# A change to a kernel

A Trainium2 kernel in raw Bass. Each change is traced through the code before it is run; then its result is given, and at the end why.

## The inputs

From the reference program:

~~~python
D_MODEL = 1024
BATCH = 1
SEQ = 512
DEPTH = 1
CHUNK = 64
QBLOCK = 128
PEER_BLOCK = 128
D_MIX = D_MODEL
SSD_WIDTH = D_MIX // 2
SSD_HEAD_DIM = 64
SSD_HEADS = SSD_WIDTH // SSD_HEAD_DIM
SSD_GROUPS = 2
SSD_HPG = SSD_HEADS // SSD_GROUPS
SSD_STATE = 128
SSD_CONV = 4
SSD_CONV_CH = SSD_WIDTH + 2 * SSD_GROUPS * SSD_STATE
DIFF_WIDTH = D_MIX - SSD_WIDTH
DIFF_HEAD_DIM = 64
DIFF_HEADS = DIFF_WIDTH // (2 * DIFF_HEAD_DIM)
ROPE_THETA = 10000.0
IN_WIDTH = SSD_WIDTH + SSD_CONV_CH + SSD_HEADS + 3 * DIFF_WIDTH
PEER_HEADS = 8
PEER_NKEYS = 128
PEER_EXPERTS = PEER_NKEYS * PEER_NKEYS
PEER_TOPK = 16
PEER_QDIM = 256
PEER_HALF = PEER_QDIM // 2
PLE_DIM = 256
EPS = 1e-6
kernel_name = "hybrid_ssd_diffattn_peer_block"
~~~

The reference program's inputs, by name, type and shape:

~~~text
x: float32 [1, 512, 1024]
p: float32 [1, 1, 512, 256]
positions: int32 [1, 512]
norm_mix_g: float32 [1, 1024]
w_in: float32 [1, 1024, 3080]
conv_w: float32 [1, 4, 1024]
conv_b: float32 [1, 1024]
dt_bias: float32 [1, 8]
a_log: float32 [1, 8]
d_skip: float32 [1, 8]
ssd_norm_g: float32 [1, 512]
q_norm_g: float32 [1, 64]
k_norm_g: float32 [1, 64]
lam_vecs: float32 [1, 4, 64]
diff_norm_g: float32 [1, 128]
w_out: float32 [1, 1024, 1024]
norm_ffn_g: float32 [1, 1024]
peer_wq: float32 [1, 1024, 2048]
peer_k1: float32 [1, 128, 128]
peer_k2: float32 [1, 128, 128]
peer_u: float32 [1, 16384, 1024]
peer_v: float32 [1, 16384, 1024]
ple_proj: float32 [1, 256, 1024]
ple_norm_g: float32 [1, 1024]
ple_gate_norm_g: float32 [1, 1024]
ple_gate_w: float32 [1, 1024, 1024]
~~~

## The kernel

This version passes the check below. Parts that the changes do not touch are left out, as marked.

~~~python
import math
from contextlib import ExitStack
import numpy as np
import concourse.bass as bass
from concourse import mybir
F32 = mybir.dt.float32
F32R = mybir.dt.float32r
I32 = mybir.dt.int32
U32 = mybir.dt.uint32
ALU = mybir.AluOpType
ACT = mybir.ActivationFunctionType
AX = mybir.AxisListType
P = 128
T = 512
D = 1024
TB = T // P
DC = D // P
HD = 64
SSD_H, SSD_G, SSD_N, SSD_W = 8, 2, 128, 512
HPG = SSD_H // SSD_G
TAPS = 4
DIFF_H = 4
CHUNK = 64
XBC_C = 1024 // P
PH, NK, TOPK = 8, 128, 16
LISTS = 2 * PH
# ... lines 27 to 30 left out
PLE = 256
PC = PLE // P
EPS = 1e-6
LAM_INIT = 0.2
# ... lines 35 to 41 left out
K_ID, K_TRI, K_NEG, K_IOTA, K_URO, K_NRO, K_INV = 0, 128, 256, 384, 512, 640, 704
K_END = 736
R_DTB, R_ALOG, R_DSK, R_QG, R_KG, R_LAM, R_DG, R_SG = 0, 8, 16, 24, 88, 152, 408, 536
R_END = 1048
C_MIX, C_FFN, C_GATE, C_CW, C_CB = 0, 8, 16, 24, 56
C_END = 64
UR = 4
GT = 32
KB = 1024
STEP_TOK = 8
LOOP_A = 72
EXP_AT, TURN_AT = 64, 68
FIRST_GATHER = 12
# ... lines 55 to 60 stand in the diff
        eng.wait_ge(sem, value)
class Line:
    def __init__(self, eng, sem):
        self.eng, self.sem, self.count, self.last = eng, sem, {}, None
    def did(self, ins, sem=None):
        sem = sem or self.sem
        n = self.count[id(sem)] = self.count.get(id(sem), 0) + 1
        ins.then_inc(sem, 1)
        self.last = (sem, n)
    def settle(self):
        self.eng.wait_ge(*self.last)
def col(ap, i):
    return ap[:, i:i + 1]
def spread_last(ap, n):
    return ap.unsqueeze(len(ap.shape)).to_broadcast([*ap.shape, n])
class Semaphores:
    def __init__(self, nc):
        self.nc, self.all = nc, []
# ... lines 79 to 81 left out
    def free(self):
        self.nc.clear_and_free_semaphores(self.all)
# ... lines 84 to 120 stand in the diff
    return last
def turn_blocks(pe, bank, name, made, per_block, src, ident):
    outs = {}
    def turn(t, c):
        if c not in outs:
            outs[c] = bank.take(pe, name, c)
        return pe.transpose(outs[c][:, t * P:(t + 1) * P], src(t, c), ident)
    for half in range(2):
        for t in range(TB - 1):
            pe.wait_ge(made, per_block * (t + 1))
            for c in range(half * DC // 2, (half + 1) * DC // 2):
                turn(t, c)
    pe.wait_ge(made, per_block * TB)
    for c in range(DC):
        turn(TB - 1, c).then_inc(bank.done, 1)
def mixer_tiles():
    out = []
# ... lines 138 to 144 stand in the diff
            out.insert(-2 * TB + 1, (("dt", 0), "dtraw_done", 1))
    for t in range(TB):
# ... lines 147 to 159 left out
    units = TB * DIFF_H
    scores_of = lambda i: [(("s", i, c), "probs_ready", 2 * i + c + 1) for c in range(2)]
    out += scores_of(0)
    for i in range(units + 2):
# ... lines 164 to 166 left out
            out += [(("aT", i - 1), "attnT_ready", i)]
        if 0 <= i - 2:
# ... lines 169 to 176 stand in the diff
    out += [(("pq", f), "qT_ready", f + 1) for f in range(LISTS)]
    out += [(("ps", i), "scores_ready", i + 1) for i in range(TB * LISTS // 4)]
    return out
class Banks:
    def __init__(self, psum, tiles, sems, done, order=range(8), skip=0):
        self.psum, self.sems, self.done, self.order, self.skip = psum, sems, done, list(order), skip
        self.index = {name: n for n, (name, _, _) in enumerate(tiles)}
        self.frees = [(s, v) for _, s, v in tiles]
        self.n = psum.shape[1]
    def at(self, *name):
        return self.psum[:, self.order[self.index[name] % self.n], :]
    def take(self, pe, *name):
        i = self.index[name] - self.n
        if i >= 0:
            s, v = self.frees[i]
            pe.wait_ge(self.sems[s], v)
        return self.at(*name)
    def filled(self, eng, *name):
        eng.wait_ge(self.done, self.index[name] + 1 - self.skip)
        return self.at(*name)
def mixer_and_retrieval(nc, shared, io, h_dram, e_dram):
    h = shared["h"]
    con, cols = shared["con"], shared["cols"]
# ... lines 200 to 210 stand in the diff
                 "qksq_ready", "qkms_ready", "qkroot_ready", "qk_ready", "xbc_ready", "abs_ready", "edt_ready",
# ... lines 212 to 223 stand in the diff
        rows = sb("m_rows", [P, R_END])
        qx_at = nc.sbuf_base
        nT_hi = sb("m_nT_hi", [P, DC, T], F32R)
# ... lines 227 to 236 stand in the diff
        v = at("m_v", [P, TB, 512], 8)
        xs = at("m_xs", [P, TB, SSD_W], 16)
        btok = at("m_btok", [P, TB, SSD_G * SSD_N], 24)
# ... lines 240 to 245 stand in the diff
        posi = sb("m_posi", [P, TB], I32)
        small = sb("m_small", [P, 64])
        ropeA = sb("m_ropeA", [P, 2, 512])
        ropeB = sb("m_ropeB", [P, 2, 512])
        dtT = ropeB[0:SSD_H, 0, :]
        qn = sb("m_qn", [P, TB, 2, 512])
# ... lines 252 to 254 left out
        e_junk = dec[:, 1, :, :].rearrange("p a b -> p (a b)")
# ... lines 256 to 266 left out
        ident = con[:, K_ID:K_ID + P]
# ... lines 268 to 274 stand in the diff
        X_DT, X_NA, X_DA, X_NCS, X_ECS, X_A, X_B, X_C = range(8)
        a_rate = small[:, 16:24]
        lam = small[:, 24:30]
        qT = lambda hh: qkT[:, hh, :]
        kT = lambda hh: qkT[:, DIFF_H + hh, :]
        units = [(b, hh) for b in range(TB) for hh in range(DIFF_H)]
# ... lines 281 to 310 stand in the diff
            for t in range(TB):
                sp.dma_start(h_dram[t], h[:, t, :]).then_inc(sem["h_stored"], 16)
            for n in range(2, LISTS // 2):
                weights.load(sp, N_Q + n, io["w_q"][n])
# ... lines 315 to 336 stand in the diff
            out = bank.take(pe, "dtT", 0)
# ... lines 338 to 347 left out
                        pe.wait_ge(sem["dtT_ready"], 1)
# ... lines 349 to 365 left out
            for t in range(TB):
                tok = slice(t * P, (t + 1) * P)
# ... lines 368 to 377 left out
                for g in range(SSD_G):
                    last = pe.matmul(out[:, g * P:(g + 1) * P], xbcT[:, 4 + g, tok], xbcT[:, 6 + g, tok], start=True, stop=True)
                tile_done(last)
# ... lines 381 to 387 stand in the diff
                for hh in range(SSD_H):
# ... lines 389 to 403 left out
                if t == 1:
                    pe.wait_ge(sem["qk_ready"], 4 * TB)
                    for i in range(2 * DIFF_H):
                        out = bank.take(pe, "qkT", i)
                        which, hh = i // DIFF_H, i % DIFF_H
# ... lines 409 to 411 left out
            pe.wait_ge(sem["qkT_ready"], 2 * DIFF_H)
            pe.wait_ge(sem["v_ready"], 2 * TB)
            def score_unit(i):
                b, hh = units[i]
                kend = (b + 1) * P
                pair = [bank.take(pe, "s", i, c) for c in range(2)]
# ... lines 418 to 423 stand in the diff
                    score_unit(i + 1)
                if 0 <= i - 1 < len(units):
                    b, hh = units[i - 1]
# ... lines 427 to 431 left out
                if 0 <= i - 2:
                    b, hh = units[i - 2]
# ... lines 434 to 438 left out
                if i < PC:
                    pe.wait_ge(sem["p_loaded"], 16)
                    out = bank.take(pe, "pT", i)
# ... lines 442 to 463 stand in the diff
                out = bank.take(pe, "pq", f)
# ... lines 465 to 471 stand in the diff
                t, f0 = i // 4, (i % 4) * 4
# ... lines 473 to 475 left out
                tile_done(last)
# ... lines 477 to 488 stand in the diff
            act.wait_ge(sem["sine_asked"], 1)
            me.did(act.activation(ang[:, 3, :, :], ang[:, 0, :, :], ACT.Sin, scale=0.5), sem["sine_ready"])
            me.did(act.activation(ang[:, 4, :, :], ang[:, 0, :, :], ACT.Sin), sem["sine_ready"])
# ... lines 492 to 497 stand in the diff
            def square_qk(i):
# ... lines 499 to 501 left out
                me.did(act.activation(sqj[:, 0:256], src, ACT.Square), sem["qksq_ready"])
# ... lines 503 to 507 left out
                act.wait_ge(sem["conv_done"], c + 1)
# ... lines 509 to 514 left out
                me.did(act.copy(v[:, t, half * 256:(half + 1) * 256], src), sem["v_ready"])
            for t in range(TB):
                src = bank.filled(act, "xsT", t)
                me.did(act.copy(xs[:, t, :], src), sem["xs_ready"])
                src = bank.filled(act, "bT", t)
                me.did(act.copy(btok[:, t, :], src[:, 0:SSD_G * SSD_N]), sem["btok_ready"])
            for t in range(TB):
                act.wait_ge(sem["ncs_ready"], t + 1)
                me.did(act.activation(dts[:, X_ECS, t, :], dts[:, X_NCS, t, :], ACT.Exp, scale=-1.0), sem["ecs_ready"])
                for g in range(SSD_G):
# ... lines 525 to 530 left out
                    for r in range(HPG):
                        hh = g * HPG + r
# ... lines 533 to 537 left out
                    me.did(act.copy(zs[:, t, half * 256:(half + 1) * 256], src), sem["z_copied"])
                if t == 1:
                    for i in range(2 * DIFF_H):
                        src = bank.filled(act, "qkT", i)
                        if i < DIFF_H:
                            me.did(act.activation(qkT[:, i, :], src, ACT.Copy, scale=HD ** -0.5), sem["qkT_ready"])
                        else:
                            me.did(act.copy(qkT[:, i, :], src), sem["qkT_ready"])
# ... lines 546 to 552 stand in the diff
                    for c in range(2):
# ... lines 554 to 557 left out
                        me.did(act.activation(prob[:, i % 2, c, 0:kend], src[:, 0:kend], ACT.Exp, bias=red[:, i % 8, c:c + 1],
                                              accum_out=red[:, i % 8, 4 + c:5 + c]), sem["probs_ready"])
                if 0 <= i - 1 < len(units):
                    b, hh = units[i - 1]
                    src = bank.filled(act, "aT", i - 1)
                    if i - 1 >= 2:
                        act.wait_ge(sem["pe_tile"], bank.index[("o", i - 3)] + 1)
                    me.did(act.copy(attnT[:, (i - 1) % 2, 0:b + 1, :], src[:, 0:(b + 1) * P].rearrange("p (k q) -> p k q", q=P)),
                           sem["attnT_ready"])
                if 0 <= i - 2:
                    b, hh = units[i - 2]
                    src = bank.filled(act, "o", i - 2)
# ... lines 570 to 589 stand in the diff
                me.did(act.activation(xn(t)[:, n * 256:(n + 1) * 256], h[:, t, n * 256:(n + 1) * 256], ACT.Square, accum_out=hsq[:, t, n:n + 1]), sem["hsq_ready"])
                if n == 3:
                    act.wait_ge(sem["hms_ready"], t + 1)
                    me.did(act.activation(hst[:, 2, t:t + 1], hst[:, 1, t:t + 1], ACT.Sqrt), sem["hroot_ready"])
# ... lines 594 to 600 stand in the diff
        @block.vector
        def _(dve):
            me = Line(dve, sem["dve_line"])
# ... lines 604 to 625 stand in the diff
            step(dve.tensor_tensor(A0, inv, spread_last(posf[:, :], 32), ALU.mult))
# ... lines 627 to 654 left out
                         sem["conv_done"] if k == 0 else None)
# ... lines 656 to 658 left out
            step(dve.tensor_tensor(DT(X_DT), src[:, 0:32].rearrange("p (t n) -> p t n", t=TB), bias, ALU.add), sem["dtraw_done"])
# ... lines 660 to 677 left out
            for i in range(4 * TB):
                w, half, t = i // (2 * TB), i // TB % 2, i % TB
                src = bank.filled(dve, "qk"[w], half * TB + t)[:, 0:256]
                dve.wait_ge(sem["qksq_ready"], i + 1)
# ... lines 682 to 688 stand in the diff
                for side in range(2):
# ... lines 690 to 696 stand in the diff
                                       ra.rearrange("p (h d) -> p h d", d=HD), spread_last(qks[:, 3, i, :], HD), ALU.mult), sem["qk_ready"])
            h8 = lambda ap: ap.rearrange("p (h d) -> p h d", d=HD)
            for t in range(TB):
                src = bank.filled(dve, "cs", t)
                step(dve.tensor_scalar(dts[:, X_NCS, t, :], src[:, 0:SSD_H], -1.0, None, ALU.mult), sem["ncs_ready"])
                dve.wait_ge(sem["xs_ready"], t + 1)
# ... lines 703 to 732 left out
                dve.wait_ge(sem["z_ready"], t + 1)
# ... lines 734 to 747 left out
            def combine(i):
                b, hh = units[i]
# ... lines 750 to 758 left out
            def square_outputs(b):
                dve.wait_ge(sem["o_ready"], DIFF_H * (b + 1))
                for hh in range(DIFF_H):
                    o = qn[:, b, 0, hh * P:(hh + 1) * P]
# ... lines 763 to 768 stand in the diff
                if i >= 1:
# ... lines 770 to 799 stand in the diff
                    src = bank.filled(dve, "h", n * TB + t)[:, 0:256]
                    hv = h[:, t, n * 256:(n + 1) * 256]
                    me.did(dve.tensor_tensor(hv, hv, src, ALU.add), sem["h_ready"])
                    if n == 3:
                        dve.wait_ge(sem["hsq_ready"], n * TB + t + 1)
                        step(dve.tensor_reduce(hst[:, 0, t:t + 1], hsq[:, t, :], AX.X, ALU.add))
                        step(dve.tensor_scalar(hst[:, 1, t:t + 1], hst[:, 0, t:t + 1], 1.0 / D, EPS, ALU.mult, ALU.add), sem["hms_ready"])
# ... lines 807 to 812 stand in the diff
                                                ALU.mult, ALU.subtract), sem["hn_ready"])
            dve.wait_ge(sem["gain_loaded"], 16)
            dve.wait_ge(sem["h_stored"], 16 * TB)
            me.did(dve.tensor_tensor(h[:, TB - 1, :], xn(0), gain, ALU.mult), sem["row_ready"])
# ... lines 817 to 821 left out
def experts_and_embedding(nc, shared, io, act_dram, gate_dram, h_dram, e_dram, out):
    con, hn_hi, hn_lo, scores, h = (shared[k] for k in ("con", "hn_hi", "hn_lo", "scores", "h"))
# ... lines 824 to 831 left out
    new_sem = Semaphores(nc)
    with ExitStack() as ctx:
        sb = lambda n, s, d=F32: ctx.enter_context(nc.sbuf_tensor(n, s, d))
        S = lambda n: new_sem("s_" + n)
        ring = lambda n, k: [S(f"{n}{i}") for i in range(k)]
        tile_loaded, hi_ready, lo_ready, tile_used, act_ready, act_stored = (
            ring(n, UR) for n in ("tile_loaded", "hi_ready", "lo_ready", "tile_used", "act_ready", "act_stored"))
# ... lines 839 to 847 left out
        psum = ctx.enter_context(nc.psum_tensor("s_psum", [P, 8, 512], F32))
# ... lines 849 to 856 left out
        rows = [h[:, s, :] for s in range(TB - 1)] + [more_rows[:, s, :] for s in range(U_RING - (TB - 1))]
        raw_at = nc.sbuf_base
        raw = sb("s_raw", [P, UR, D])
        hi = sb("s_hi", [P, UR, D], F32R)
        lo_at = nc.sbuf_base
        lo = sb("s_lo", [P, UR, D], F32R)
# ... lines 863 to 873 left out
        cut = {}
        at = 0
# ... lines 876 to 878 left out
        for name, bank, at_col, n in (("left", 2, 0, PAIRS), ("leftf", 2, PAIRS, PAIRS), ("cand0", 3, 0, PH * CAND),
                                      ("cand1", 6, 0, PH * CAND), ("cid", 7, 0, PH * CAND), ("posf", 2, 2 * PAIRS, PAIRS)):
# ... lines 881 to 887 left out
        posf, left, leftf = (cut[n].rearrange("p (h k) -> p h k", h=PH) for n in ("posf", "left", "leftf"))
# ... lines 889 to 906 left out
        at = lambda name, shape, offset, dtype=F32: nc.alloc_sbuf_tensor_at(name, shape, dtype, offset=offset)
        W = [P, DC, Weights.WIDTH]
# ... lines 909 to 921 left out
        cols, e_rstd = shared["cols"], shared["e_rstd"]
        E = lambda n: new_sem("e_" + n)
        sem = {n: E(n) for n in ("sq_ready", "ms_ready", "root_ready", "xn_ready", "high_ready", "nT_ready", "gate_ready", "added",
                                 "stored", "pe_tile", "e_loaded", "gain_loaded", "out_done", "dve_line")}
# ... lines 926 to 929 left out
        bank = Banks(psum, tiles, sem, sem["pe_tile"], order=(4, 5, 2, 3, 6, 7, 0, 1), skip=8)
        v_rows = io["v_t"].rearrange("i p d -> (i p) d")
        ident, iota = con[:, K_ID:K_ID + P], con[:, K_IOTA:K_IOTA + P]
# ... lines 933 to 1098 left out
                                   made=(sem["nT_ready"], 0) if n == t == 0 else None)
# ... lines 1100 to 1168 left out
                act.wait_ge(sem["ms_ready"], t + 1)
                act.activation(st[:, 2, t, 0:1], st[:, 1, t, 0:1], ACT.Sqrt).then_inc(sem["root_ready"], 1)
# ... lines 1171 to 1178 left out
                act.activation(nT_hi[:, c, :], src, ACT.Copy, scale=col(cols, C_GATE + c)).then_inc(sem["high_ready"], 1)
# ... lines 1180 to 1288 left out
            def step(ins):
                nonlocal done
                ins.then_inc(dve_line, 1)
                done += 1
                dve.wait_ge(dve_line, done)
# ... lines 1294 to 1369 left out
            def step(ins, s=None):
                me.did(ins, s)
                me.settle()
# ... lines 1373 to 1375 left out
                step(dve.tensor_scalar(st[:, 1, t, 0:1], st[:, 0, t, 0:1], 1.0 / D, EPS, ALU.mult, ALU.add), sem["ms_ready"])
                dve.wait_ge(sem["root_ready"], t + 1)
# ... lines 1378 to 1394 left out
                dve.wait_ge(sem["high_ready"], c + 1)
                me.did(dve.scalar_tensor_tensor(nT_lo[:, c, :], bank.at("nT", c), col(cols, C_GATE + c), nT_hi[:, c, :].bitcast(F32),
                                                ALU.mult, ALU.subtract), sem["nT_ready"])
            dve.wait_ge(sem["e_loaded"], 16)
            dve.wait_ge(sem["gain_loaded"], 16)
# ... lines 1400 to 1407 left out
def block_kernel(nc, io, out):
# ... lines 1409 to 1412 left out
    with ExitStack() as ctx:
        sb = lambda c, n, s, d=F32: c.enter_context(nc.sbuf_tensor(n, s, d))
        shared = {"h": sb(ctx, "h", [P, TB, D]), "con": sb(ctx, "con", [P, K_END]), "cols": sb(ctx, "cols", [P, C_END]),
                  "e_rstd": sb(ctx, "e_rstd", [P, 2 * TB])}
# ... lines 1417 to 1423 left out
    con = np.zeros((P, K_END), np.float32)
# ... lines 1425 to 1444 left out
    w_in = one["w_in"]
    z0, x0, t0, q0 = 0, SSD_W, SSD_W + 1024, SSD_W + 1024 + SSD_H
    cut = [w_in[:, x0:x0 + 1024], w_in[:, q0:q0 + 512], w_in[:, q0 + 512:q0 + 1024], w_in[:, q0 + 1024:q0 + 1536], w_in[:, z0:z0 + 512]]
# ... lines 1448 to 1456 left out
        "w_in": weight_tiles(np.concatenate(cut, axis=1)),
        "w_dt": by_feature(w_in[:, t0:q0]),
        "w_out": weight_tiles(one["w_out"]),
# ... lines 1460 to 1471 left out
    io = {k[3:]: nc.dram_tensor(k, v.shape, mybir.dt.from_np(v.dtype), kind="ExternalInput").ap() for k, v in arrays.items()}
# ... lines 1473 to 1476 left out
~~~

## The check

Each version is built for the chip and then run in the instruction-level simulator with its race detector on. The run must end, and the outputs must be finite and agree with the reference within bounds. A version can fail by a data race, a semaphore race, a deadlock, NaN or inf, wrong values, a read of memory that it has not written, or a refusal by the build. The simulator fills memory that was never written with NaN and refuses most reads of bytes that still belong to an earlier tile.

## Change 1, to the kernel above

~~~diff
--- before.py
+++ after.py
@@ -55,6 +55,8 @@
 DT = T - P
 U_RING = 4
 DOTS_1, DOTS_T, DOTS_J = 3, 16, 12
+SSD_ROOT_AT = 6
+PIN_AT = (2, 3)
 DOT_AT = (1, 2, 3, 4, 5, 6, 8, 9, 11, 12, 14, 16, 17, 19, 20, 22)
 def reached(eng, sem, value):
     if not (isinstance(value, int) and value <= 0):
@@ -84,37 +86,58 @@
         self.nc.all_engine_barrier()
 class Weights:
     WIDTH = 256
-    def __init__(self, sb, new_sem, tag, count, raw=None, hi=None, lo=None):
-        self.count = count
+    PIECE = 2
+    def __init__(self, sb, new_sem, tag, count, raw=None, hi=None, lo=None, first_in_pieces=False):
+        self.count, self.pieces = count, DC // self.PIECE if first_in_pieces else 1
         ring = lambda name, dtype: [t[:, i, :, :] for t in [sb(f"{tag}_w_{name}", [P, 2, DC, self.WIDTH], dtype)] for i in range(2)]
         self.raw = raw or ring("raw", F32)
         self.hi = hi or ring("hi", F32R)
         self.lo = lo or ring("lo", F32R)
         self.loaded, self.hi_ready, self.lo_ready, self.used = (
             [new_sem(f"{tag}_w_{n}{i}") for i in range(2)] for n in ("loaded", "hi_ready", "lo_ready", "used"))
+        self.piece_loaded = [new_sem(f"{tag}_w_piece{k}") for k in range(self.pieces)]
+    def cuts(self, n):
+        return n // 2 + 1 + (self.pieces - 1 if n % 2 == 0 else 0)
+    def load_first(self, sp, src):
+        src = src.rearrange("p (c n) -> p c n", c=DC)
+        for k in range(self.pieces):
+            cs = slice(k * self.PIECE, (k + 1) * self.PIECE)
+            sp.dma_start(self.raw[0][:, cs, :], src[:, cs, :]).then_inc(self.piece_loaded[k], 16)
+    def cut_first(self, pool):
+        for k in range(self.pieces):
+            cs = slice(k * self.PIECE, (k + 1) * self.PIECE)
+            pool.wait_ge(self.piece_loaded[k], 16)
+            pool.tensor_scalar(self.hi[0][:, cs, :], self.raw[0][:, cs, :], 1.0, 1.0, ALU.mult, ALU.mult).then_inc(self.hi_ready[0], 1)
+            pool.wait_ge(self.hi_ready[0], k + 1)
+            pool.tensor_tensor(self.lo[0][:, cs, :], self.raw[0][:, cs, :], self.hi[0][:, cs, :].bitcast(F32), ALU.subtract)\
+                .then_inc(self.lo_ready[0], 1)
     def load(self, sp, n, src):
         if n >= 2:
-            sp.wait_ge(self.lo_ready[n % 2], n // 2)
+            sp.wait_ge(self.lo_ready[n % 2], self.cuts(n - 2))
         sp.dma_start(self.raw[n % 2], src.rearrange("p (c n) -> p c n", c=DC)).then_inc(self.loaded[n % 2], 16)
     def cut_one(self, pool, n):
         s = n % 2
-        pool.wait_ge(self.loaded[s], 16 * (n // 2 + 1))
+        pool.wait_ge(self.loaded[s], 16 * (n // 2 + (self.pieces == 1 or s == 1)))
         if n >= 2:
             pool.wait_ge(self.used[s], n // 2)
         pool.tensor_scalar(self.hi[s], self.raw[s], 1.0, 1.0, ALU.mult, ALU.mult).then_inc(self.hi_ready[s], 1)
-        pool.wait_ge(self.hi_ready[s], n // 2 + 1)
+        pool.wait_ge(self.hi_ready[s], self.cuts(n))
         pool.tensor_tensor(self.lo[s], self.raw[s], self.hi[s].bitcast(F32), ALU.subtract).then_inc(self.lo_ready[s], 1)
     def cut(self, pool):
-        for n in range(self.count):
+        if self.pieces > 1:
+            self.cut_first(pool)
+        for n in range(self.pieces > 1, self.count):
             self.cut_one(pool, n)
     def ready(self, pe, n):
-        pe.wait_ge(self.lo_ready[n % 2], n // 2 + 1)
+        pe.wait_ge(self.lo_ready[n % 2], self.cuts(n))
         return self.hi[n % 2], self.lo[n % 2]
-def product(pe, out, left, right, made=None):
+def product(pe, out, left, right, made=None, cut_in=None):
     n_blocks = DC
     for d in range(n_blocks):
         if made:
             pe.wait_ge(made[0], made[1] + d + 1)
+        if cut_in and d % Weights.PIECE == 0:
+            pe.wait_ge(cut_in, d // Weights.PIECE + 1)
         pe.matmul(out, left(0, d), right(0, d), start=(d == 0), stop=False)
         pe.matmul(out, left(0, d), right(1, d), start=False, stop=False)
         last = pe.matmul(out, left(1, d), right(0, d), start=False, stop=(d == n_blocks - 1))
@@ -138,7 +161,7 @@
     out += [(("xT", c), "nT_ready", c + 1) for c in range(DC)]
     out += [(("xbc", c), "conv_done", c + 1) for c in range(XBC_C)]
     out += [(("dtT", 0), "dtT_ready", 1)]
-    for name, ready in (("q", "qk_roped"), ("k", "qk_roped"), ("v", "v_ready")):
+    for name, ready in (("q", "qk_ready"), ("k", "qk_ready"), ("v", "v_ready")):
         base = 2 * TB if name == "k" else 0
         out += [((name, i), ready, base + i + 1) for i in range(2 * TB)]
         if name == "q":
@@ -169,8 +192,9 @@
             out += [(("o", i - 2), "o_ready", i - 1)]
         if i < PC:
             out += [(("pT", i), "pT_ready", i + 1)]
-        elif i < PC + 2 * TB:
+        elif i < PC + TB:
             out += [(("e", i - PC), "e_ready", 2 * (i - PC) + 2)]
+    out += [(("e", i), "e_ready", 2 * i + 2) for i in range(TB, 2 * TB)]
     out += [(("yT", c), "nT_ready", DC + c + 1) for c in range(DC)]
     out += [(("h", i), "h_ready", i + 1) for i in range(4 * TB)]
     out += [(("hnT", c), "hn_ready", c + 1) for c in range(DC)]
@@ -200,11 +224,13 @@
     hn_hi, hn_lo, scores, hn_at = (shared[k] for k in ("hn_hi", "hn_lo", "scores", "hn_at"))
     hn = (hn_hi, hn_lo)
     N_IN = 12
-    N_Q = N_IN + 4
+    N_PLE = N_IN
+    N_OUT = N_PLE + 1
+    N_Q = N_OUT + 4
     new_sem = Semaphores(nc)
     with ExitStack() as ctx:
         sb = lambda n, s, d=F32: ctx.enter_context(nc.sbuf_tensor(n, s, d))
-        names = ["high_ready", "nT_ready", "x_again", "wdt_hi_ready", "wdt_lo_ready", "conv_done", "dtT_ready", "dtraw_done", "qk_roped", "v_ready", "z_copied", "z_ready", "qkT_ready", "xs_ready",
+        names = ["high_ready", "nT_ready", "x_again", "wdt_hi_ready", "wdt_lo_ready", "conv_done", "dtT_ready", "dtraw_done", "v_ready", "z_copied", "z_ready", "qkT_ready", "xs_ready",
                  "btok_ready", "ncs_ready", "decay_ready", "m_ready", "y_ready", "state_ready", "probs_ready",
                  "attnT_ready", "o_ready", "h_ready", "const_loaded", "dtw_loaded", "pe_tile", "act_line",
                  "dve_line", "sumsq_ready", "ms_ready", "root_ready", "xn_ready", "sine_asked", "sine_ready",
@@ -212,12 +238,13 @@
                  "dt_asked", "lam_asked", "lam_exp", "xdt_ready", "ecs_ready", "attn_ready", "bias_ready",
                  "fin_sq", "fin_ms", "fin_root", "mix_ready", "aexp_ready", "alog_go",
                  "hsq_ready", "hms_ready", "hroot_ready", "hxn_ready", "hhigh_ready", "hn_ready", "qT_ready", "scores_ready",
-                 "k_loaded", "gain_loaded", "h_stored", "row_ready", "p_loaded", "wp_loaded", "pT_ready", "e_ready", "e_stored"]
+                 "k_loaded", "gain_loaded", "h_stored", "row_ready", "con_loaded", "cols_loaded", "p_loaded", "pThi_ready", "pT_ready", "e_ready", "e_stored",
+                 "scan_ready", "one_set", "root_asked", "ssd_ms", "ssd_root", "early_ms", "early_root", "e_ms", "e_root"]
         sem = {n: new_sem("m_" + n) for n in names}
         x_loaded = [new_sem(f"m_x_loaded{t}") for t in range(TB)]
         psum = ctx.enter_context(nc.psum_tensor("m_psum", [P, 8, 512], F32))
         bank = Banks(psum, mixer_tiles(), sem, sem["pe_tile"])
-        weights = Weights(sb, new_sem, "m", N_Q + LISTS // 2)
+        weights = Weights(sb, new_sem, "m", N_Q + LISTS // 2, first_in_pieces=True)
         wdt = sb("m_wdt", [P, DC, SSD_H])
         wdt_hi = sb("m_wdt_hi", [P, DC, SSD_H], F32R)
         wdt_lo = sb("m_wdt_lo", [P, DC, SSD_H], F32R)
@@ -227,10 +254,10 @@
         nT_lo = sb("m_nT_lo", [P, DC, T], F32R)
         nT = (nT_hi, nT_lo)
         qx = nc.alloc_sbuf_tensor_at("r_qx", [P, LISTS, T], F32, offset=qx_at)
-        wp = nc.alloc_sbuf_tensor_at("e_wp", [P, PC, D], F32, offset=qx_at)
+        pT_hi = nc.alloc_sbuf_tensor_at("e_pT_hi", [P, PC, T], F32R, offset=qx_at)
+        pT_lo = nc.alloc_sbuf_tensor_at("e_pT_lo", [P, PC, T], F32R, offset=qx_at + 4 * KB)
+        pT = (pT_hi, pT_lo)
         pin = nc.alloc_sbuf_tensor_at("e_p", [P, TB, PLE], F32, offset=qx_at + 8 * KB)
-        pT = nc.alloc_sbuf_tensor_at("e_pT", [P, PC, T], F32, offset=qx_at + 12 * KB)
-        e = nc.alloc_sbuf_tensor_at("e_raw", [P, TB, D], F32, offset=qx_at + 16 * KB)
         mix = h
         at = lambda n, s, kb: nc.alloc_sbuf_tensor_at(n, s, F32, offset=hn_at + kb * KB)
         zs = at("m_zs", [P, TB, SSD_W], 0)
@@ -240,6 +267,7 @@
         tab = at("m_tab", [P, 4, TB, 2, HD // 2], 28)
         xbcT = at("m_xbcT", [P, XBC_C, T], 32)
         qkT = at("m_qkT", [P, 2 * DIFF_H, T], 48)
+        e = at("e_raw", [P, TB, D], 16)
         ang = sb("m_ang", [P, 5, TB, HD // 2])
         x_in = xbcT[:, :, :].rearrange("p c t -> p (c t)").rearrange("p (t d) -> p t d", t=TB)
         posf = sb("m_posf", [P, TB])
@@ -268,7 +296,8 @@
         xn = lambda t: qn[:, t, :, :].rearrange("p a n -> p (a n)")
         keys = ang[:, :, :, :].rearrange("p a t r -> p (a t r)")[:, 0:2 * NK].rearrange("p (a k) -> p a k", a=2)
         gain = ropeA[:, :, :].rearrange("p a n -> p (a n)")
-        ss, ms, root, rstd = (small[:, 4 * i:4 * i + 4] for i in range(4))
+        ss = small[:, 48:56].rearrange("p (t a) -> p t a", a=2)
+        ms, root, rstd = (small[:, 4 * i:4 * i + 4] for i in range(1, 4))
         ssq, msq, rootq, rstdq = (fin[:, i, :] for i in range(4))
         qks = sb("m_qks", [P, 4, 4 * TB, 4])
         hsq, hst = qks[:, 0, 0:TB, :], qks[:, 1, 0:4, :]
@@ -281,30 +310,41 @@
         block = ctx.enter_context(nc.Block())
         @block.sync
         def _(sp):
-            for t in (0, 2, 1, 3):
+            def load_x(t):
                 sp.dma_start(x_in[:, t, :], io["x"][t * P:(t + 1) * P, :]).then_inc(x_loaded[t], 16)
-            sp.dma_start(con[:, :], io["consts"]).then_inc(sem["const_loaded"], 16)
-            sp.dma_start(cols[:, :], io["cols"]).then_inc(sem["const_loaded"], 16)
+            load_x(0)
+            sp.dma_start(con[:, :], io["consts"]).then_inc(sem["con_loaded"], 16)
+            for t in range(1, TB):
+                load_x(t)
+            sp.dma_start(cols[:, :], io["cols"]).then_inc(sem["cols_loaded"], 16)
+            weights.load_first(sp, io["w_in"][0])
+            weights.load(sp, 1, io["w_in"][1])
             sp.dma_start(rows[:, :], io["rows"]).then_inc(sem["const_loaded"], 16)
             sp.dma_start(posi[:, :], io["positions"]).then_inc(sem["const_loaded"], 16)
             sp.dma_start(wdt[:, :, :], io["w_dt"].rearrange("p (c n) -> p c n", c=DC)).then_inc(sem["dtw_loaded"], 16)
-            for n in range(N_IN):
+            for n in range(2, N_IN):
                 weights.load(sp, n, io["w_in"][n])
-            for n in range(2):
-                weights.load(sp, N_IN + n, io["w_out"][n])
-            sp.wait_ge(weights.used[1], N_IN // 2)
+            weights.load(sp, N_PLE, io["w_ple"])
+            weights.load(sp, N_OUT, io["w_out"][0])
+            for half in range(2):
+                n = N_IN - 1 - half
+                sp.wait_ge(weights.used[n % 2], n // 2 + 1)
             sp.dma_start(pin[:, :, :], io["p"].rearrange("(t p) d -> p t d", p=P)).then_inc(sem["p_loaded"], 16)
-            sp.dma_start(wp[:, :, :], io["w_ple"].rearrange("p (c n) -> p c n", c=PC)).then_inc(sem["wp_loaded"], 16)
-            for n in range(2, 4):
-                weights.load(sp, N_IN + n, io["w_out"][n])
-            for t in range(TB):
+            weights.load(sp, N_OUT + 1, io["w_out"][1])
+            weights.load(sp, N_OUT + 2, io["w_out"][2])
+            def store_e(t):
                 sp.wait_ge(sem["e_ready"], 4 * (t + 1))
                 sp.dma_start(e_dram[t], e[:, t, :]).then_inc(sem["e_stored"], 16)
+            for t in range(TB // 2):
+                store_e(t)
             sp.wait_ge(sem["pe_tile"], bank.index[("yT", DC - 1)] + 1)
             for t in range(TB):
                 sp.dma_start(h[:, t, :], io["x"][t * P:(t + 1) * P, :]).then_inc(sem["x_again"], 16)
             sp.dma_start(keys, io["keys"].rearrange("p (a k) -> p a k", a=2)).then_inc(sem["k_loaded"], 16)
             sp.dma_start(gain, io["ffn_gain"]).then_inc(sem["gain_loaded"], 16)
+            for t in range(TB // 2, TB):
+                store_e(t)
+            weights.load(sp, N_OUT + 3, io["w_out"][3])
             for n in range(2):
                 weights.load(sp, N_Q + n, io["w_q"][n])
             sp.wait_ge(sem["h_ready"], 4 * TB)
@@ -315,22 +355,25 @@
             sp.wait_ge(sem["h_stored"], 16 * TB)
         @block.gpsimd
         def _(pool):
+            weights.cut_first(pool)
+            weights.cut_one(pool, 1)
             pool.wait_ge(sem["dtw_loaded"], 16)
             pool.tensor_copy(wdt_hi[:, :, :], wdt[:, :, :]).then_inc(sem["wdt_hi_ready"], 1)
             pool.wait_ge(sem["wdt_hi_ready"], 1)
             pool.tensor_tensor(wdt_lo[:, :, :], wdt[:, :, :], wdt_hi[:, :, :].bitcast(F32), ALU.subtract).then_inc(sem["wdt_lo_ready"], 1)
-            weights.cut(pool)
+            for n in range(2, N_Q + LISTS // 2):
+                weights.cut_one(pool, n)
         @block.tensor
         def _(pe):
             def tile_done(ins):
                 ins.then_inc(sem["pe_tile"], 1)
-            pe.wait_ge(sem["const_loaded"], 64)
+            pe.wait_ge(sem["con_loaded"], 16)
             turn_blocks(pe, bank, "xT", sem["xn_ready"], 1, lambda t, c: mix[:, t, c * P:(c + 1) * P], ident)
             for c in range(XBC_C):
-                w = weights.ready(pe, c // 2)
+                w = weights.ready(pe, c // 2) if c else (weights.hi[0], weights.lo[0])
                 out = bank.take(pe, "xbc", c)
                 tile_done(product(pe, out, lambda part, d: w[part][:, d, (c % 2) * P:(c % 2 + 1) * P], lambda part, d: nT[part][:, d, :],
-                                  made=(sem["nT_ready"], 0) if c == 0 else None))
+                                  made=(sem["nT_ready"], 0) if c == 0 else None, cut_in=weights.lo_ready[0] if c == 0 else None))
                 if c % 2:
                     pe.drain().then_inc(weights.used[c // 2 % 2], 1)
             pe.wait_ge(sem["wdt_lo_ready"], 1)
@@ -381,7 +424,7 @@
                 for half in range(2):
                     project(N_IN - 2 + half, "z", half, t)
                     if t == TB - 1:
-                        pe.drain().then_inc(weights.used[half], 1)
+                        pe.drain().then_inc(weights.used[(N_IN - 2 + half) % 2], 1)
                 pe.wait_ge(sem["xdt_ready"], 2 * t + 1)
                 pe.wait_ge(sem["m_ready"], 2 * t + 2)
                 out = bank.take(pe, "y", t)
@@ -418,6 +461,17 @@
                 for c in range(2):
                     rowsl = slice(c * HD, (c + 1) * HD)
                     tile_done(pe.matmul(pair[c][:, 0:kend], qT(hh)[rowsl, b * P:kend], kT(hh)[rowsl, 0:kend], start=True, stop=True))
+            def layer_input(j):
+                t, half = j // 2, j % 2
+                w = [part.rearrange("p c n -> p (c n)").rearrange("p (c n) -> p c n", c=PC) for part in weights.ready(pe, N_PLE)]
+                pe.wait_ge(sem["pT_ready"], PC)
+                out = bank.take(pe, "e", j)
+                cs, tok = slice(half * 512, (half + 1) * 512), slice(t * P, (t + 1) * P)
+                for c in range(PC):
+                    pe.matmul(out, pT_hi[:, c, tok], w[0][:, c, cs], start=(c == 0), stop=False)
+                    pe.matmul(out, pT_hi[:, c, tok], w[1][:, c, cs], start=False, stop=False)
+                    last = pe.matmul(out, pT_lo[:, c, tok], w[0][:, c, cs], start=False, stop=(c == PC - 1))
+                tile_done(last)
             score_unit(0)
             for i in range(len(units) + 2):
                 if i + 1 < len(units):
@@ -442,22 +496,20 @@
                     for t in range(TB):
                         last = pe.transpose(out[:, t * P:(t + 1) * P], pin[:, t, i * P:(i + 1) * P], ident)
                     tile_done(last)
-                elif i < PC + 2 * TB:
-                    t, half = (i - PC) // 2, (i - PC) % 2
-                    pe.wait_ge(sem["wp_loaded"], 16)
-                    pe.wait_ge(sem["pT_ready"], PC)
-                    out = bank.take(pe, "e", i - PC)
-                    for c in range(PC):
-                        last = pe.matmul(out, pT[:, c, t * P:(t + 1) * P], wp[:, c, half * 512:(half + 1) * 512], start=(c == 0), stop=(c == PC - 1))
-                    tile_done(last)
-            turn_blocks(pe, bank, "yT", sem["mix_ready"], 2, lambda t, c: mix[:, t, c * P:(c + 1) * P], ident)
+                elif i < PC + TB:
+                    layer_input(i - PC)
+            for j in range(TB, 2 * TB):
+                layer_input(j)
+            pe.drain().then_inc(weights.used[N_PLE % 2], 1)
+            pe.wait_ge(sem["scan_ready"], SSD_G * TB)
+            turn_blocks(pe, bank, "yT", sem["mix_ready"], 1, lambda t, c: mix[:, t, c * P:(c + 1) * P], ident)
             for n in range(4):
-                w = weights.ready(pe, N_IN + n)
+                w = weights.ready(pe, N_OUT + n)
                 for t in range(TB):
                     out = bank.take(pe, "h", n * TB + t)[:, 0:256]
                     tile_done(product(pe, out, lambda part, d: nT[part][:, d, t * P:(t + 1) * P], lambda part, d: w[part][:, d, :],
                                       made=(sem["nT_ready"], DC) if n == t == 0 else None))
-                pe.drain().then_inc(weights.used[n % 2], 1)
+                pe.drain().then_inc(weights.used[(N_OUT + n) % 2], 1)
             turn_blocks(pe, bank, "hnT", sem["hxn_ready"], 1, lambda t, c: xn(t)[:, c * P:(c + 1) * P], ident)
             for f in range(LISTS):
                 w = weights.ready(pe, N_Q + f // 2)
@@ -465,7 +517,7 @@
                 tile_done(product(pe, out, lambda part, d: w[part][:, d, (f % 2) * P:(f % 2 + 1) * P], lambda part, d: hn[part][:, d, :],
                                   made=(sem["hn_ready"], 0) if f == 0 else None))
                 if f % 2:
-                    pe.drain().then_inc(weights.used[f // 2 % 2], 1)
+                    pe.drain().then_inc(weights.used[(N_Q + f // 2) % 2], 1)
             pe.wait_ge(sem["k_loaded"], 16)
             pe.wait_ge(sem["qT_ready"], LISTS)
             for i in range(TB * LISTS // 4):
@@ -477,12 +529,14 @@
         @block.scalar
         def _(act):
             me = Line(act, sem["act_line"])
-            for t in range(TB // 2):
+            act.wait_ge(sem["one_set"], 1)
+            me.did(act.activation(small[:, 57:58], small[:, 56:57], ACT.Sqrt), sem["root_asked"])
+            for t in range(TB):
                 act.wait_ge(x_loaded[t], 16)
-                me.did(act.activation(mix[:, t, :], x_in[:, t, :], ACT.Square, accum_out=col(ss, t)), sem["sumsq_ready"])
-            act.wait_ge(sem["ms_ready"], 1)
-            me.did(act.activation(root, ms, ACT.Sqrt), sem["root_ready"])
-            act.wait_ge(sem["const_loaded"], 64)
+                me.did(act.activation(mix[:, t, 0:512], x_in[:, t, 0:512], ACT.Square, accum_out=ss[:, t, 0:1]), sem["sumsq_ready"])
+                act.wait_ge(sem["ms_ready"], t + 1)
+                me.did(act.activation(col(root, t), col(ms, t), ACT.Sqrt), sem["root_ready"])
+            act.wait_ge(sem["cols_loaded"], 16)
             for c in range(DC):
                 src = bank.filled(act, "xT", c)
                 me.did(act.activation(nT_hi[:, c, :], src, ACT.Copy, scale=col(cols, C_MIX + c)), sem["high_ready"])
@@ -492,6 +546,7 @@
             me.did(act.copy(dtT, bank.filled(act, "dtT", 0)[0:SSD_H, :]), sem["dtT_ready"])
             act.wait_ge(sem["abs_ready"], 1)
             me.did(act.activation(dts[:, X_B, :, :], dts[:, X_A, :, :], ACT.Exp, scale=-1.0), sem["edt_ready"])
+            act.wait_ge(sem["const_loaded"], 32)
             me.did(act.activation(a_rate, rows[:, R_ALOG:R_ALOG + 8], ACT.Exp), sem["aexp_ready"])
             act.wait_ge(sem["lam_asked"], 1)
             me.did(act.activation(lam[:, 2:4], lam[:, 0:2], ACT.Exp), sem["lam_exp"])
@@ -546,7 +601,19 @@
             act.wait_ge(sem["z_copied"], 2 * TB)
             for t in range(TB):
                 me.did(act.activation(zs[:, t, :], zs[:, t, :], ACT.Silu), sem["z_ready"])
+            def take_layer_input(j):
+                src = bank.filled(act, "e", j)
+                me.did(act.copy(e[:, j // 2, (j % 2) * 512:(j % 2) * 512 + 512], src), sem["e_ready"])
+                if j:
+                    act.wait_ge(sem["e_ready"], 2 * j)
+                me.did(act.activation(e_junk, src, ACT.Square, accum_out=ssq[:, 24 + j:25 + j]), sem["e_ready"])
             for i in range(len(units) + 2):
+                if i == SSD_ROOT_AT:
+                    act.wait_ge(sem["ssd_ms"], 1)
+                    me.did(act.activation(rootq[:, 0:8], msq[:, 0:8], ACT.Sqrt), sem["ssd_root"])
+                if i == len(units):
+                    act.wait_ge(sem["early_ms"], 1)
+                    me.did(act.activation(rootq[:, 8:20], msq[:, 8:20], ACT.Sqrt), sem["early_root"])
                 if i < len(units):
                     b, hh = units[i]
                     kend = (b + 1) * P
@@ -570,20 +637,18 @@
                     me.did(act.activation(qn[:, b, 0, hh * P:(hh + 1) * P], src[:, 0:P], ACT.Copy, scale=red[:, (i - 2) % 8, 6:7]), sem["o_ready"])
                 j = i - 1
                 if 0 <= j < PC:
-                    me.did(act.copy(pT[:, j, :], bank.filled(act, "pT", j)), sem["pT_ready"])
-                elif PC <= j < PC + 2 * TB:
-                    j -= PC
-                    src = bank.filled(act, "e", j)
-                    me.did(act.copy(e[:, j // 2, (j % 2) * 512:(j % 2) * 512 + 512], src), sem["e_ready"])
-                    if j:
-                        act.wait_ge(sem["e_ready"], 2 * j)
-                    me.did(act.activation(e_junk, src, ACT.Square, accum_out=ssq[:, 24 + j:25 + j]), sem["e_ready"])
+                    me.did(act.copy(pT_hi[:, j, :], bank.filled(act, "pT", j)), sem["pThi_ready"])
+                elif PC <= j < PC + TB:
+                    take_layer_input(j - PC)
             act.wait_ge(sem["fin_ms"], 1)
-            me.did(act.activation(rootq[:, 0:28], msq[:, 0:28], ACT.Sqrt), sem["fin_root"])
-            act.wait_ge(sem["e_stored"], 16 * TB)
+            me.did(act.activation(rootq[:, 20:24], msq[:, 20:24], ACT.Sqrt), sem["fin_root"])
+            for j in range(TB, 2 * TB):
+                take_layer_input(j)
             for c in range(DC):
                 src = bank.filled(act, "yT", c)
                 me.did(act.copy(nT_hi[:, c, :], src), sem["high_ready"])
+            act.wait_ge(sem["e_ms"], 1)
+            me.did(act.activation(rootq[:, 24:28], msq[:, 24:28], ACT.Sqrt), sem["e_root"])
             for i in range(4 * TB):
                 n, t = i // TB, i % TB
                 act.wait_ge(sem["h_ready"], i + 1)
@@ -594,7 +659,7 @@
             for c in range(DC):
                 src = bank.filled(act, "hnT", c)
                 me.did(act.activation(hn_hi[:, c, :], src, ACT.Copy, scale=col(cols, C_FFN + c)), sem["hhigh_ready"])
-            act.wait_ge(weights.used[1], N_Q // 2)
+            act.wait_ge(weights.used[(N_Q - 1) % 2], (N_Q - 1) // 2 + 1)
             for f in range(LISTS):
                 src = bank.filled(act, "pq", f)
                 me.did(act.copy(qx[:, f, :], src), sem["qT_ready"])
@@ -604,22 +669,23 @@
             def step(ins, s=None):
                 me.did(ins, s)
                 me.settle()
-            for t in range(TB // 2, TB):
+            dve.memset(small[:, 56:57], 1.0).then_inc(sem["one_set"], 1)
+            for t in range(TB):
                 dve.wait_ge(x_loaded[t], 16)
-                me.did(dve.tensor_tensor_reduce(mix[:, t, :], x_in[:, t, :], x_in[:, t, :], 1.0, 0.0, ALU.mult, ALU.add, col(ss, t)), sem["sumsq_ready"])
-            dve.wait_ge(sem["sumsq_ready"], TB)
-            step(dve.tensor_scalar(ms, ss, 1.0 / D, EPS, ALU.mult, ALU.add), sem["ms_ready"])
-            dve.wait_ge(sem["root_ready"], 1)
-            step(dve.reciprocal(rstd, root))
-            dve.wait_ge(x_loaded[0], 16)
-            dve.wait_ge(x_loaded[1], 16)
-            for t in range(TB):
+                step(dve.tensor_tensor_reduce(mix[:, t, 512:D], x_in[:, t, 512:D], x_in[:, t, 512:D], 1.0, 0.0, ALU.mult, ALU.add, ss[:, t, 1:2]))
+                dve.wait_ge(sem["sumsq_ready"], t + 1)
+                step(dve.tensor_scalar(col(ms, t), ss[:, t, 0:1], ss[:, t, 1:2], 1.0 / D, ALU.add, ALU.mult))
+                step(dve.tensor_scalar(col(ms, t), col(ms, t), EPS, None, ALU.add), sem["ms_ready"])
+                dve.wait_ge(sem["root_ready"], t + 1)
+                step(dve.reciprocal(col(rstd, t), col(root, t)))
                 me.did(dve.tensor_scalar(mix[:, t, :], x_in[:, t, :], col(rstd, t), None, ALU.mult), sem["xn_ready"])
-            dve.wait_ge(sem["const_loaded"], 64)
+            dve.wait_ge(sem["cols_loaded"], 16)
             for c in range(DC):
                 dve.wait_ge(sem["high_ready"], c + 1)
                 me.did(dve.scalar_tensor_tensor(nT_lo[:, c, :], bank.at("xT", c), col(cols, C_MIX + c), nT_hi[:, c, :].bitcast(F32), ALU.mult, ALU.subtract),
                        sem["nT_ready"])
+            dve.wait_ge(sem["con_loaded"], 16)
+            dve.wait_ge(sem["const_loaded"], 32)
             step(dve.tensor_copy(posf[:, :], posi[:, :]))
             A0, A1, A2 = (ang[:, i, :, :] for i in range(3))
             inv = con[:, K_INV:K_INV + 32].unsqueeze(1).to_broadcast([P, TB, 32])
@@ -682,7 +748,7 @@
                 step(dve.tensor_reduce(qks[:, 2, i, :], sqj[:, 0:256].rearrange("p (h d) -> p h d", d=HD), AX.X, ALU.add))
                 me.did(dve.tensor_scalar(qks[:, 0, i, :], qks[:, 2, i, :], 1.0 / HD, EPS, ALU.mult, ALU.add), sem["qkms_ready"])
                 two = lambda ap: ap.rearrange("p (h two r) -> p h two r", two=2, r=32)
-                ra, rb = ropeA[:, i % 2, 0:256], ropeB[:, i % 2, 0:256]
+                ra, rb = bank.at("qk"[w], half * TB + t)[:, 256:512], ropeB[:, i % 2, 0:256]
                 q4, a4, b4 = two(src), two(ra), two(rb)
                 cosg = tab[:, 2 * w, t, :, :].unsqueeze(1).to_broadcast([P, 4, 2, 32])
                 me.did(dve.tensor_tensor(a4, q4, cosg, ALU.mult))
@@ -690,7 +756,7 @@
                     sing = tab[:, 2 * w + 1, t, side, :].unsqueeze(1).to_broadcast([P, 4, 32])
                     me.did(dve.tensor_tensor(b4[:, :, side, :], q4[:, :, 1 - side, :], sing, ALU.mult))
                 me.settle()
-                step(dve.tensor_tensor(ra, ra, rb, ALU.add), sem["qk_roped"])
+                step(dve.tensor_tensor(ra, ra, rb, ALU.add))
                 dve.wait_ge(sem["qkroot_ready"], i + 1)
                 step(dve.reciprocal(qks[:, 3, i, :], qks[:, 1, i, :]))
                 step(dve.tensor_tensor(qn[:, t, w, half * 256:(half + 1) * 256].rearrange("p (h d) -> p h d", d=HD),
@@ -763,6 +829,23 @@
                     me.did(dve.tensor_tensor_reduce(ropeA[:, b % 2, hh * P:(hh + 1) * P], o, o, 1.0, 0.0, ALU.mult, ALU.add,
                                                     col(ssq, 8 + 4 * b + hh)))
                 me.settle()
+            def finish_scan(t):
+                for g in range(SSD_G):
+                    yg = mix[:, t, g * 256:(g + 1) * 256]
+                    me.did(dve.scalar_tensor_tensor(yg, yg, col(rstdq, 2 * t + g), rows[:, R_SG + 256 * g:R_SG + 256 * g + 256], ALU.mult, ALU.mult),
+                           sem["scan_ready"])
+            def scale_outputs(t0, t1):
+                n0, n1 = 8 + DIFF_H * t0, 8 + DIFF_H * t1
+                step(dve.reciprocal(rstdq[:, n0:n1], rootq[:, n0:n1]))
+                step(dve.tensor_scalar(rstdq[:, n0:n1], rstdq[:, n0:n1], 1.0 - LAM_INIT, None, ALU.mult))
+                for t in range(t0, t1):
+                    for hh in range(DIFF_H):
+                        me.did(dve.scalar_tensor_tensor(mix[:, t, SSD_W + hh * P:SSD_W + (hh + 1) * P], qn[:, t, 0, hh * P:(hh + 1) * P],
+                                                        col(rstdq, 8 + DIFF_H * t + hh), rows[:, R_DG:R_DG + P], ALU.mult, ALU.mult),
+                               sem["mix_ready"] if hh == DIFF_H - 1 else None)
+            def low_input(j):
+                dve.wait_ge(sem["pThi_ready"], j + 1)
+                me.did(dve.tensor_tensor(pT_lo[:, j, :], bank.at("pT", j), pT_hi[:, j, :].bitcast(F32), ALU.subtract), sem["pT_ready"])
             for i in range(len(units) + 1):
                 if i < len(units):
                     find_maxima(i)
@@ -770,30 +853,34 @@
                     combine(i - 1)
                 if 1 <= i <= TB:
                     gate_scan(i - 1)
+                if i == TB:
+                    step(dve.tensor_scalar(msq[:, 0:8], ssq[:, 0:8], SSD_G / SSD_W, EPS, ALU.mult, ALU.add), sem["ssd_ms"])
+                if i == SSD_ROOT_AT + 1:
+                    dve.wait_ge(sem["ssd_root"], 1)
+                    step(dve.reciprocal(rstdq[:, 0:8], rootq[:, 0:8]))
+                if SSD_ROOT_AT + 1 <= i < SSD_ROOT_AT + 1 + TB:
+                    finish_scan(i - SSD_ROOT_AT - 1)
+                if i < 12:
+                    if i in PIN_AT:
+                        low_input(PIN_AT.index(i))
                 if i >= DIFF_H + 2 and (i - 2) % DIFF_H == 0:
                     square_outputs((i - 2) // DIFF_H - 1)
-            dve.wait_ge(sem["e_ready"], 4 * TB)
-            step(dve.tensor_reduce(msq[:, 24:28], ssq[:, 24:32].rearrange("p (t a) -> p t a", a=2), AX.X, ALU.add))
-            step(dve.tensor_scalar(msq[:, 24:28], msq[:, 24:28], 1.0 / D, EPS, ALU.mult, ALU.add))
+                    if (i - 2) // DIFF_H == TB - 1:
+                        step(dve.tensor_scalar(msq[:, 8:20], ssq[:, 8:20], 1.0 / P, EPS, ALU.mult, ALU.add), sem["early_ms"])
+            dve.wait_ge(sem["early_root"], 1)
+            scale_outputs(0, TB - 1)
             square_outputs(TB - 1)
-            me.did(dve.tensor_scalar(msq[:, 0:8], ssq[:, 0:8], SSD_G / SSD_W, EPS, ALU.mult, ALU.add))
-            step(dve.tensor_scalar(msq[:, 8:24], ssq[:, 8:24], 1.0 / P, EPS, ALU.mult, ALU.add), sem["fin_ms"])
+            step(dve.tensor_scalar(msq[:, 20:24], ssq[:, 20:24], 1.0 / P, EPS, ALU.mult, ALU.add), sem["fin_ms"])
             dve.wait_ge(sem["fin_root"], 1)
-            step(dve.reciprocal(rstdq[:, 0:24], rootq[:, 0:24]))
-            me.did(dve.reciprocal(shared["e_rstd"][:, 0:TB], rootq[:, 24:28]))
-            step(dve.tensor_scalar(rstdq[:, 8:24], rstdq[:, 8:24], 1.0 - LAM_INIT, None, ALU.mult))
-            for t in range(TB):
-                for g in range(SSD_G):
-                    yg = mix[:, t, g * 256:(g + 1) * 256]
-                    me.did(dve.scalar_tensor_tensor(yg, yg, col(rstdq, 2 * t + g), rows[:, R_SG + 256 * g:R_SG + 256 * g + 256], ALU.mult, ALU.mult),
-                           sem["mix_ready"] if g else None)
-                for hh in range(DIFF_H):
-                    me.did(dve.scalar_tensor_tensor(mix[:, t, SSD_W + hh * P:SSD_W + (hh + 1) * P], qn[:, t, 0, hh * P:(hh + 1) * P],
-                                                    col(rstdq, 8 + 4 * t + hh), rows[:, R_DG:R_DG + P], ALU.mult, ALU.mult),
-                           sem["mix_ready"] if hh == DIFF_H - 1 else None)
+            scale_outputs(TB - 1, TB)
             for c in range(DC):
                 dve.wait_ge(sem["high_ready"], DC + c + 1)
                 me.did(dve.tensor_tensor(nT_lo[:, c, :], bank.at("yT", c), nT_hi[:, c, :].bitcast(F32), ALU.subtract), sem["nT_ready"])
+            dve.wait_ge(sem["e_ready"], 4 * TB)
+            step(dve.tensor_reduce(msq[:, 24:28], ssq[:, 24:32].rearrange("p (t a) -> p t a", a=2), AX.X, ALU.add))
+            step(dve.tensor_scalar(msq[:, 24:28], msq[:, 24:28], 1.0 / D, EPS, ALU.mult, ALU.add), sem["e_ms"])
+            dve.wait_ge(sem["e_root"], 1)
+            me.did(dve.reciprocal(shared["e_rstd"][:, 0:TB], rootq[:, 24:28]))
             dve.wait_ge(sem["x_again"], 16 * TB)
             for n in range(4):
                 for t in range(TB):
@@ -807,6 +894,7 @@
                         dve.wait_ge(sem["hroot_ready"], t + 1)
                         step(dve.reciprocal(hst[:, 3, t:t + 1], hst[:, 2, t:t + 1]))
                         me.did(dve.tensor_scalar(xn(t), h[:, t, :], hst[:, 3, t:t + 1], None, ALU.mult), sem["hxn_ready"])
+            dve.wait_ge(sem["e_stored"], 16 * TB)
             for c in range(DC):
                 dve.wait_ge(sem["hhigh_ready"], c + 1)
                 me.did(dve.scalar_tensor_tensor(hn_lo[:, c, :], bank.at("hnT", c), col(cols, C_FFN + c), hn_hi[:, c, :].bitcast(F32),
~~~

### Trace

1. Hunks in order.
 - Constants: `SSD_ROOT_AT`, `PIN_AT`.
 - `Weights`: slot 0's first tile arrives in 4 pieces; thresholds become `cuts(n)`. `product` gains `cut_in`.
 - `mixer_tiles`: q and k banks are freed by `qk_ready`; four `e` tiles move after the unit loop.
 - Numbering: N_PLE=12, N_OUT=13, N_Q=17, 25 weight tiles. Semaphore names change.
 - Addresses: `pT_hi`, `pT_lo`, `pin` at `qx_at` +0, +4, +8 KB; `e` at `hn_at`+16 KB; `ss` at `small[48:56]`.
 - sp: new load order and split constant semaphores. pool: pieces first.
 - PE: `layer_input` with split operands; `scan_ready`; yT waits one `mix_ready` per t.
 - ACT and DVE: per-token input norm; rope `ra` in PSUM; norm roots in stages; `e` half late; `e_stored` waited by DVE.

2. Piece counts. `cut_first` leaves `hi_ready[0]=lo_ready[0]=4`, and cuts(0)=0+1+3=4. cuts(1)=1, cuts(2)=5, cuts(12)=10, cuts(16)=12. `load_first` uses `piece_loaded`, so `loaded[0]` is 16 after n=2, and `cut_one(2)` waits 16*(1+0)=16. For n=12, loads 2,4,...,12 give 96 and the wait is 16*6. Odd n waits 16*(n//2+1). The second phase has pieces=1: cuts=n//2+1, `load` waits n//2, and the loaded term adds True, as before. In `product`, d=0,2,4,6 wait 1..4 on `lo_ready[0]`; lo follows hi for that piece. Only pool increments it, and it reaches 5 only after `used[0]>=1`. This closes.

3. Weight ring from 10 on. z increments `used[0]` and `used[1]` to 6. sp loads 12 after cuts(10)=9, and 13 after cuts(11)=6. It then waits both `used` at 6, loads pin, then loads 14 (cuts(12)=10) and 15 (cuts(13)=7). Pool cut 14 needs `used[0]>=7`, given by `pe.drain().then_inc(weights.used[N_PLE % 2], 1)`. Cut 15 needs `used[1]>=7`, from tile 13 in the first h trip. Load 16 waits cuts(14)=11, loads 17 and 18 wait cuts(15)=8 and cuts(16)=12. ACT's wait before `qx` is `used[0]>=9`: n=0,2,...,16 is nine increments. No cycle: sp's `store_e(0)` and `store_e(1)` need only tile 12 and ACT's first four inputs.

4. Constants. con, cols and rows+posi have thresholds 16, 16, 32. PE waits con before `ident`; ACT and DVE wait cols before C_MIX; DVE waits con and 32 before `posi` and `inv`; ACT waits 32 before `rows`. The two const DMAs share a semaphore but only the full total is awaited.

5. Input norm. For t, ACT squares columns 0:512 into `ss[:,t,0]`, DVE columns 512:1024 into `ss[:,t,1]`. DVE settles its own, waits `sumsq_ready` t+1, forms `ms`, settles; ACT waits `ms_ready` t+1; DVE waits `root_ready` t+1. Trips 0 and 3 are alike and no wait looks ahead. DVE's overwrite of ACT's junk half follows `root_ready`. The (a+b)/D form has one pointer and one immediate. `small[:,56:57]` is memset before `one_set`. Other uses of `small` columns 48 to 57 are not visible in the printed lines.

6. Rope in PSUM. Could ACT or PE touch the bank while DVE writes columns 256:512? `dve.wait_ge(sem["qksq_ready"], i + 1)` puts ACT's read first, the tile is filled before, and PE takes the bank again only at `qk_ready`. `a4` covers all 256 columns before `ra` is read. The Trainium skill says a VectorE instruction may take at most one tensor input from PSUM: `q4` with `cosg`, `q4` with `sing`, `ra` with `rb`, `ra` with `qks` each have one, and the fp32 output is 4 bytes wide. Indices agree: tile k i gives 8+i+1, and DVE's counter is w*8+half*4+t+1.

7. pT and the loop start. Tile indices counted from s0: s0=0,1; s1=2,3; pT0=4; s2=5,6; aT0=7; pT1=8; s3=9,10; aT1=11; o0=12; e0=13. o0 reuses pT0's bank and waits `pT_ready` 1, from DVE i=2, which needs ACT i=1. e0 at PE i=2 waits `pT_ready` 2, from DVE i=3. Is that a cycle? DVE i=3 needs s3 (issued earlier in PE i=2), probs 2, and `pThi_ready` 2 from ACT i=2, which needs aT1 and o0, both before e0. No cycle. ACT's read of the pT bank precedes DVE's through `pThi_ready`.

8. Overlays at `qx_at`. pin lands in nT_hi after both `used` waits, behind the last z matmuls. yT's copies overwrite `pT_hi`, `pT_lo` and pin only after `pe_tile` passes yT. The Trainium skill's TensorE page says MATMULs start and complete in program order, so layer-input reads are finished.

9. `e` at 16..32 KB covers xs (16..24), btok (24..28), tab (28..32). The first write is ACT i=3, after e0 is filled, so after `pT_ready` 2 at DVE i=3; DVE's loops before the units (tab, the scan) are past and PE's btok matmuls precede e0. If hidden `gate_scan` reads xs: e j=0,1 cover xs[0], xs[1], finished by DVE i=3; j=3 covers xs[3], at ACT i=6 after `ssd_ms`, which follows gate_scan(3). For j=2, covering xs[2], DVE i=3 has already done gate_scan(2) before `low_input(1)`. At the far end, DVE waits `e_stored` 64 before `hn_lo`. ACT writes `hn_hi` without that wait; the allocation lines are left out, but hn_hi is 16 KB, so with hn_hi at `hn_at` it ends where `e` begins.

10. Staged roots. DVE i=4 sets `ssd_ms`; ACT i=6 waits it; DVE i=7 waits `ssd_root`, needing ACT up to i=5, which needs DVE combine(4) at i=5. finish_scan runs at i=7..10, 8 increments, matching `SSD_G * TB`. `early_ms` is set at i=14 after square_outputs(2), needing `o_ready` 12 from ACT i=13; ACT waits it at i=16. Then `fin_ms` needs `o_ready` 16, from ACT i=17, before ACT's wait. `mix_ready` totals 4, in t order.
 Does the `msq[:, 0:8]` step read settled `ssq`? It directly follows gate_scan(3), whose end is among the lines left out; a Vector read after an unsettled Vector write is unsafe by the Trainium skill. The printed lines do not decide this.

11. Tail. Before e4 stand s15 c1, aT13, o12, aT14, o13, aT15, o14, o15, so e4 waits `probs_ready` 32, e7 waits aT14, yT4 waits `e_ready` 10. ACT takes e4..e7 after `fin_ms`, which needs no late `e`. DVE does the yT lows, then waits `e_ready` 16 and sets `e_ms`; ACT waits `e_ms` after its yT copies. No cycle. `e_junk` reuse is held by `e_ready` 2j.

12. Layer-input values. A [P,8,256] slot is 2048 columns, equal to 2 by 1024, and the flat load keeps that order. hi*hi + hi*lo + lo*hi keeps the precision, and all operands are F32R like the existing products.

13. Weighing. No printed line yields a fault. The riskiest new access is `e` over xs, btok and tab, closed by `pT_ready` before e0 and by `e_stored` before `hn_lo`. What stays open is the hidden end of `gate_scan`. The forecast is a pass.

Verdict before the run: it passes the check (chance of passing: 80 in 100).

### Result

The version passed the check.

## Why change 1 passed

A near version failed with a semaphore race:

~~~text
SemaphoreRace: Pool (I-151) waits for semaphore $186 m_w_loaded0 >= 16, which can be met by SP (I-70) (incremented it to 16) and also by SP (I-73) (incremented it to 64): on hardware the wait may pass after either.
~~~

From that version to this one:

~~~diff
--- before.py
+++ after.py
@@ -96,4 +96,5 @@
         self.loaded, self.hi_ready, self.lo_ready, self.used = (
             [new_sem(f"{tag}_w_{n}{i}") for i in range(2)] for n in ("loaded", "hi_ready", "lo_ready", "used"))
+        self.piece_loaded = [new_sem(f"{tag}_w_piece{k}") for k in range(self.pieces)]
     def cuts(self, n):
         return n // 2 + 1 + (self.pieces - 1 if n % 2 == 0 else 0)
@@ -102,9 +103,9 @@
         for k in range(self.pieces):
             cs = slice(k * self.PIECE, (k + 1) * self.PIECE)
-            sp.dma_start(self.raw[0][:, cs, :], src[:, cs, :]).then_inc(self.loaded[0], 16)
+            sp.dma_start(self.raw[0][:, cs, :], src[:, cs, :]).then_inc(self.piece_loaded[k], 16)
     def cut_first(self, pool):
         for k in range(self.pieces):
             cs = slice(k * self.PIECE, (k + 1) * self.PIECE)
-            pool.wait_ge(self.loaded[0], 16 * (k + 1))
+            pool.wait_ge(self.piece_loaded[k], 16)
             pool.tensor_scalar(self.hi[0][:, cs, :], self.raw[0][:, cs, :], 1.0, 1.0, ALU.mult, ALU.mult).then_inc(self.hi_ready[0], 1)
             pool.wait_ge(self.hi_ready[0], k + 1)
@@ -117,5 +118,5 @@
     def cut_one(self, pool, n):
         s = n % 2
-        pool.wait_ge(self.loaded[s], 16 * self.cuts(n))
+        pool.wait_ge(self.loaded[s], 16 * (n // 2 + (self.pieces == 1 or s == 1)))
         if n >= 2:
             pool.wait_ge(self.used[s], n // 2)
~~~

The easiest place to break was the first weight tile, whose four DMAs are issued back to back and cut one by one. In the near version all four did `.then_inc(self.loaded[0], 16)` and Pool waited 16, 32, 48 and 64 on that semaphore. The message says the wait for 16 can be met by I-70, which brought it to 16, and also by I-73, which brought it to 64.

The DMA page of the Trainium skill gives the rule: with two DMAs in flight on one semaphore, a later one's early engine increments can fill the count, so a wait passes before the first has landed. Pool could then cut a piece of `raw[0]` that had not arrived.

Here each piece has `self.piece_loaded[k]`, incremented by one DMA, and Pool does `pool.wait_ge(self.piece_loaded[k], 16)`. `cut_one` follows: for slot 0 the term `(self.pieces == 1 or s == 1)` adds 0, so tile 2 waits for 16 and tile 12 for 96. Later loads of one slot stay apart because `load` first waits for `lo_ready` of tile n-2, which comes after that tile's load was awaited. The rows and positions DMAs still share `const_loaded`, but every printed wait on it asks for the full 32.

The trace in hindsight. The forecast was right. Step 2 decided the first tile: it recounted the thresholds (4, 1, 5, 10, 12 and 96) and noted that `load_first` uses `piece_loaded`, but it did not ask what a shared semaphore would have done. Step 4 applied the full-total rule to the constants only, and step 13 named the `e` overlay as the riskiest access instead. Step 5 left hidden uses of `small`, step 9 the place of `hn_hi`, and step 10 the end of `gate_scan` open; the pass shows the simulator's detector met no race there, which does not settle the chip.

To carry over. When one load is split into several DMAs whose pieces are consumed as they land, check that every piece waited for separately has its own semaphore and that the slot's later thresholds on its load semaphore no longer count those pieces, or that the increments of later pieces are ordered after that wait or after the increments it counts.
